# A change to a kernel

A Trainium2 kernel in Tile. Each change is traced through the code before it is run; then its result is given, and at the end why.

## The inputs

From the reference program:

~~~python
D_MODEL = 2048
BATCH = 1
SEQ = 256
DEPTH = 1
A_HEADS = 8
A_HEAD_DIM = 128
A_WIDTH = A_HEADS * A_HEAD_DIM
MOBA_BLOCK = 256
MOBA_TOPK = 3
MOBA_QBLOCK = 64
R_HEADS = 4
R_QK_DIM = 256
R_V_DIM = 512
R_QK_WIDTH = R_HEADS * R_QK_DIM
R_V_WIDTH = R_HEADS * R_V_DIM
R_CHUNK = 256
_FF_RAW = -(-8 * D_MODEL // 3)
D_FF = -(-_FF_RAW // 256) * 256
EPS = 1e-6
SEQ_ALIGN = 256
kernel_name = "moba_retention_gated_hybrid"
_drawn_inputs = setup_inputs
def setup_inputs(seed: int = 0) -> dict:
    key = jax.random.key(seed)
    ks = jax.random.split(key, 12)
    _, in_cols = _split_points()
    f32 = jnp.float32
    def w(k, shape, fan_in):
        return jax.random.normal(k, shape, f32) * (fan_in ** -0.5)
    def gain(k, shape):
        return 1.0 + 0.02 * jax.random.normal(k, shape, f32)
    return {
        "x": jax.random.normal(ks[0], (BATCH, SEQ, D_MODEL), f32),
        "w_in": w(ks[1], (DEPTH, D_MODEL, in_cols), D_MODEL),
        "w_o_attn": w(ks[2], (DEPTH, A_WIDTH, D_MODEL), A_WIDTH),
        "w_o_ret": w(ks[3], (DEPTH, R_V_WIDTH, D_MODEL), R_V_WIDTH),
        "w_out": w(ks[4], (DEPTH, D_MODEL, D_MODEL), D_MODEL),
        "q_norm": gain(ks[5], (DEPTH, A_HEAD_DIM)),
        "k_norm": gain(ks[6], (DEPTH, A_HEAD_DIM)),
        "norm_mix": gain(ks[7], (DEPTH, D_MODEL)),
        "norm_ffn": gain(ks[8], (DEPTH, D_MODEL)),
        "w_ffn_in": w(ks[9], (DEPTH, D_MODEL, 2 * D_FF), D_MODEL),
        "w_ffn_out": w(ks[10], (DEPTH, D_FF, D_MODEL), D_FF),
    }
def setup_inputs(seed=0):
    import zlib
    import numpy as np
    out = dict(_drawn_inputs(seed))
    spreads = {}
    factors = {'q_norm': 8.0, 'k_norm': 8.0, 'norm_mix': 3.675, 'norm_ffn': 4.09}
    for name, (base, spread) in spreads.items():
        noise = np.random.default_rng([zlib.crc32(name.encode()), seed]).standard_normal(out[name].shape)
        drawn = base * np.exp(spread * noise) if base else spread * noise
        out[name] = __import__('jax').numpy.asarray(drawn.astype(out[name].dtype))
    for name, factor in factors.items():
        out[name] = (out[name] * factor).astype(out[name].dtype)
    return out
~~~

## The kernel

This version passes the check below.

~~~python
import math
from contextlib import ExitStack
import concourse.bass as bass
import concourse.tile as tile
from concourse import mybir
from concourse._compat import with_exitstack
from concourse.masks import make_identity
F32 = mybir.dt.float32
F32R = mybir.dt.float32r
AF = mybir.ActivationFunctionType
ALU = mybir.AluOpType
AX = mybir.AxisListType
PSUM = bass.MemoryType.PSUM
P = 128
S = 256
NB = S // P
D = 2048
NK = D // P
NC = 512
AH, AD = 8, 128
RH, RD, RV = 4, 256, 512
FF = 5632
NJ = FF // NC
NF = FF // P
EPS = 1e-6
FAR = 1e30
LOAD_KT = 4
FIRST = 4
WARM = 9
SPLIT_KT = 2
LOAD_AHEAD = 8
SPLIT_AHEAD = 3
@with_exitstack
def hybrid_layer_kernel(ctx, tc, xt, x, w_in, w_oa, w_or, w_out, qg, kg, gm, gf, w_fi, w_fo, out):
    nc = tc.nc
    const = ctx.enter_context(tc.tile_pool(name="const", bufs=1))
    big = ctx.enter_context(tc.tile_pool(name="big", bufs=1))
    wp = ctx.enter_context(tc.tile_pool(name="wp", bufs=1))
    ep = ctx.enter_context(tc.tile_pool(name="ep", bufs=1))
    sp = ctx.enter_context(tc.tile_pool(name="sp", bufs=1))
    ps = ctx.enter_context(tc.tile_pool(name="ps", bufs=1, space=PSUM))
    count = [0]
    def nm(s):
        count[0] += 1
        return f"{s}_{count[0]}"
    def unit(dt=F32R, shape=(P, 2048)):
        return big.tile(list(shape), dt, tag="u", bufs=14, name=nm("u"))
    def pair():
        return ep.tile([P, NB, NC], F32, tag="e", bufs=6, name=nm("e"))
    def small(w):
        return sp.tile([P, w], F32, tag="s", bufs=24, name=nm("s"))
    def bank():
        return ps.tile([P, NC], F32, tag="sd", bufs=4, name=nm("sd"))
    def split(hi, lo, src, scale=None):
        if scale is None:
            nc.scalar.activation(hi, src, AF.Copy)
            nc.vector.tensor_tensor(lo, src, hi, op=ALU.subtract)
        else:
            nc.scalar.activation(hi, src, AF.Copy, scale=scale)
            nc.vector.scalar_tensor_tensor(lo, src, scale, hi, op0=ALU.mult, op1=ALU.subtract)
    def mm3(o, lhs, rhs, start=True, stop=True):
        (lh, ll), (rh, rl) = lhs, rhs
        nc.tensor.matmul(o, lh, rh, start=start, stop=False)
        nc.tensor.matmul(o, lh, rl, start=False, stop=False)
        nc.tensor.matmul(o, ll, rh, start=False, stop=stop)
    def rsqrt(a, w):
        r = small(w)
        t = small(w)
        nc.scalar.activation(r, a, AF.Sqrt)
        nc.vector.reciprocal(r, r)
        nc.vector.tensor_tensor(t, r, r, op=ALU.mult)
        nc.vector.tensor_tensor(t, t, a, op=ALU.mult)
        nc.vector.tensor_scalar(t, t, -0.5, 1.5, op0=ALU.mult, op1=ALU.add)
        nc.vector.tensor_tensor(r, r, t, op=ALU.mult)
        return r
    chunks = []
    groups = []
    def add_chunk(w, cols, kts, lhs, evac, before=None):
        ci = len(chunks)
        chunks.append(dict(w=w, cols=cols, kts=kts, lhs=lhs, evac=evac, before=before))
        j = 0
        while j < len(kts):
            n = 1 if ci == 0 and j < FIRST else SPLIT_KT
            i = j - j % LOAD_KT
            groups.append(dict(c=ci, first=(j == 0), last=(j + n >= len(kts)), load=i, off=j - i, n=n, j=j))
            j += n
    raws = {}
    def emit_load(g):
        G = groups[g]
        C = chunks[G["c"]]
        key = (G["c"], G["load"])
        if key in raws:
            return
        kts = C["kts"][G["load"]:G["load"] + LOAD_KT]
        t = wp.tile([P, LOAD_KT, NC], F32, tag="raw", bufs=3, name=nm("raw"))
        step = groups[g]["n"] if G["c"] == 0 else LOAD_KT
        for k in range(0, len(kts), step):
            kk = kts[k:k + step]
            n = len(kk)
            c0 = 0
            for a, ln in C["cols"]:
                src = C["w"][kk[0] * P:(kk[0] + n) * P, a:a + ln].rearrange("(k p) n -> p k n", p=P)
                nc.sync.dma_start(t[:, k:k + n, c0:c0 + ln], src)
                c0 += ln
            if G["c"] == 0:
                load_xt(G["load"] + k, n)
        raws[key] = t
    parts = {}
    def emit_split(g):
        G = groups[g]
        t = raws[(G["c"], G["load"])]
        hi = wp.tile([P, SPLIT_KT, NC], F32R, tag="hi", bufs=SPLIT_AHEAD + 1, name=nm("wh"))
        lo = wp.tile([P, SPLIT_KT, NC], F32R, tag="lo", bufs=SPLIT_AHEAD + 1, name=nm("wl"))
        n = G["n"]
        split(hi[:, 0:n, :], lo[:, 0:n, :], t[:, G["off"]:G["off"] + n, :])
        parts[g] = (hi, lo)
    acc = {}
    def emit_mm(g):
        G = groups[g]
        C = chunks[G["c"]]
        if G["first"]:
            acc[G["c"]] = [ps.tile([P, NC], F32, tag="pm", bufs=4, name=nm("pm")) for _ in range(NB)]
        hi, lo = parts.pop(g)
        n = G["n"]
        for b in range(NB):
            o = acc[G["c"]][b]
            bs = slice(b * P, (b + 1) * P)
            for i in range(n):
                lh, ll = C["lhs"](C["kts"][G["j"] + i])
                mm3(o, (lh[:, bs], ll[:, bs]), (hi[:, i, :], lo[:, i, :]),
                    start=G["first"] and i == 0, stop=G["last"] and i == n - 1)
    jobs = []
    now = [0]
    def later(d, fn, *a):
        count[0] += 1
        jobs.append((now[0] + d, count[0], fn, a))
    def run_jobs(upto):
        while True:
            due = [j for j in jobs if j[0] <= upto]
            if not due:
                return
            j = min(due, key=lambda j: j[:2])
            jobs.remove(j)
            j[2](*j[3])
    g_mix = const.tile([P, NK], F32, name="g_mix")
    g_ffn = const.tile([P, NK], F32, name="g_ffn")
    nc.gpsimd.dma_start(g_mix, gm)
    zero = const.tile([P, NC], mybir.dt.bfloat16, name="zero")
    nc.vector.memset(zero, 0.0)
    warm = small(4)
    nc.scalar.activation(warm, zero[:, 0:4], AF.Copy)
    wb = bank()
    for _ in range(WARM):
        nc.tensor.matmul(wb, zero[:, 0:P], zero, start=True, stop=True)
    xtv = xt.rearrange("p (k s) -> p k s", s=S)
    hT = [(unit(shape=(P, 8, S)), unit(shape=(P, 8, S))) for _ in range(2)]
    xraw = {}
    def load_xt(kt, n):
        if kt % 4 == 0:
            xraw[kt // 4] = pair().rearrange("p b (k s) -> p (b k) s", s=S)
        nc.sync.dma_start(xraw[kt // 4][:, kt % 4:kt % 4 + n, :], xtv[:, kt:kt + n, :])
    def split_xt(kt):
        h, l = hT[kt // 8]
        split(h[:, kt % 8, :], l[:, kt % 8, :], xraw[kt // 4][:, kt % 4, :], scale=g_mix[:, kt:kt + 1])
    def lhs_h(kt):
        h, l = hT[kt // 8]
        return h[:, kt % 8, :], l[:, kt % 8, :]
    ident = const.tile([P, P], F32, name="ident")
    rel = const.tile([P, 3 * P], F32, name="rel")
    dec = const.tile([P, RH, S], F32, name="dec")
    gqk = const.tile([P, 2], F32, name="gqk")
    rstd = const.tile([P, NB], F32, name="rstd")
    rstd_q = const.tile([P, NB], F32, name="rstd_q")
    rstd_n = const.tile([P, NB], F32, name="rstd_n")
    rstd_c = const.tile([P, NB], F32, name="rstd_c")
    rstd2 = const.tile([P, NB], F32, name="rstd2")
    ss = const.tile([P, NB], F32, name="ss")
    ss2 = const.tile([P, NB, 4], F32, name="ss2")
    def build_consts():
        nc.gpsimd.dma_start(g_ffn, gf)
        nc.gpsimd.dma_start(gqk[:, 0:1], qg)
        nc.gpsimd.dma_start(gqk[:, 1:2], kg)
        make_identity(nc, ident)
        nc.gpsimd.iota(rel[:, 0:P], pattern=[[-1, P]], base=0, channel_multiplier=1, allow_small_or_imprecise_dtypes=True)
        nc.gpsimd.iota(rel[:, P:3 * P], pattern=[[-1, 2 * P]], base=P, channel_multiplier=1, allow_small_or_imprecise_dtypes=True)
        nc.gpsimd.affine_select(out=rel[:, 0:P], in_=rel[:, 0:P], compare_op=ALU.is_ge, fill=FAR, base=0,
                                pattern=[[-1, P]], channel_multiplier=1)
        nc.gpsimd.affine_select(out=rel[:, P:3 * P], in_=rel[:, P:3 * P], compare_op=ALU.is_ge, fill=FAR, base=P,
                                pattern=[[-1, 2 * P]], channel_multiplier=1)
        d = pair()[:, 0, 0:S]
        nc.gpsimd.iota(d, pattern=[[1, S]], base=0, channel_multiplier=-1, allow_small_or_imprecise_dtypes=True)
        for h in range(RH):
            nc.scalar.activation(dec[:, h, :], d, AF.Exp, scale=math.log(1.0 - 2.0 ** (-5.0 - h)))
            nc.gpsimd.affine_select(out=dec[:, h, :], in_=dec[:, h, :], compare_op=ALU.is_ge, fill=0.0, base=0,
                                    pattern=[[1, S]], channel_multiplier=-1)
    xrow = {}
    def load_x():
        for b in range(NB):
            xrow[b] = unit(F32)
            nc.sync.dma_start(xrow[b], x[b * P:(b + 1) * P, :])
    def stats():
        for b in range(NB):
            t = unit(F32)
            nc.scalar.activation(t, xrow[b], AF.Square, accum_out=ss[:, b:b + 1])
        a = small(NB)
        nc.vector.tensor_scalar(a, ss, 1.0 / D, EPS, op0=ALU.mult, op1=ALU.add)
        r = rsqrt(a, NB)
        nc.vector.tensor_copy(rstd, r)
        nc.vector.tensor_scalar(rstd_q, r, AD ** -0.5, None, op0=ALU.mult)
        nc.vector.tensor_tensor(rstd_n, r, r, op=ALU.mult)
        nc.vector.tensor_scalar(rstd_c, rstd_n, RD ** -0.5, None, op0=ALU.mult)
        nc.vector.tensor_scalar(rstd_n, rstd_n, 1.0 / AD, None, op0=ALU.mult)
        xrow.clear()
        nc.gpsimd.tensor_tensor(gqk[:, 0:1], gqk[:, 0:1], gqk[:, 1:2], op=ALU.mult)
    def split4(hi, lo, src, scale, i):
        k = slice(2 * i, 2 * i + 2)
        if isinstance(scale, list):
            for j in (2 * i, 2 * i + 1):
                split(hi[:, j, :], lo[:, j, :], src[:, j, :], scale[j])
        else:
            split(hi[:, k, :], lo[:, k, :], src[:, k, :], scale)
    def transposed(d, tok, hi, lo, scale=None):
        raw = pair().rearrange("p b (k s) -> p (b k) s", s=S)
        for f in range(4):
            later(d + f, transposed_rows, tok, raw, f)
        for i in range(2):
            later(d + 4 + i, split4, hi, lo, raw, scale, i)
    def transposed_rows(tok, raw, f):
        o = raw[f * 32:(f + 1) * 32].rearrange("p k (b q t) -> p b k q t", b=NB, t=32)
        for q in range(4):
            i = tok[q * 32:(q + 1) * 32].rearrange("p b (k f) -> p b k f", f=P)
            nc.vector.transpose(o[:, :, :, q, :], i[:, :, :, f * 32:(f + 1) * 32])
    oaT = [unit(shape=(P, AH, S)) for _ in range(2)]
    def lhs_oa(kt):
        return oaT[0][:, kt, :], oaT[1][:, kt, :]
    att = {}
    def ev_qk(a, is_k):
        def f(pm):
            A = att.setdefault(a, {})
            tok = pair()
            ssq = small(NB * 4)
            for b in range(NB):
                nc.scalar.activation(tok[:, b, :], pm[b], AF.Copy)
            q2 = pair()
            nc.vector.tensor_tensor(q2, tok, tok, op=ALU.mult)
            nc.vector.tensor_reduce(ssq, q2.rearrange("p b (h d) -> p (b h) d", d=AD), axis=AX.X, op=ALU.add)
            for b in range(NB):
                nc.vector.tensor_scalar(ssq[:, b * 4:(b + 1) * 4], ssq[:, b * 4:(b + 1) * 4],
                                        rstd_n[:, b:b + 1], EPS, op0=ALU.mult, op1=ALU.add)
            r = rsqrt(ssq, NB * 4)
            rr = sp.tile([P, NB * 4], F32, tag="rr", bufs=4, name=nm("rr"))
            for b in range(NB):
                nc.vector.tensor_scalar(rr[:, b * 4:(b + 1) * 4], r[:, b * 4:(b + 1) * 4],
                                        (rstd if is_k else rstd_q)[:, b:b + 1], None, op0=ALU.mult)
            if is_k:
                t3 = tok.rearrange("p b (h d) -> p (b h) d", d=AD)
                nc.vector.tensor_tensor(t3, t3, rr.unsqueeze(2).to_broadcast([P, NB * 4, AD]), op=ALU.mult)
            else:
                A["rq"] = rr
            u = unit(shape=(P, 2, 4, S))
            A["k" if is_k else "q"] = u
            transposed(3 if is_k else 2, tok, u[:, 0], u[:, 1], gqk[:, 0:1] if is_k else None)
        return f
    def ev_va(a):
        def f(pm):
            A = att[a]
            u = unit(shape=(P, 2, NB, NC))
            for b in range(NB):
                split(u[:, 0, b, :], u[:, 1, b, :], pm[b], rstd[:, b:b + 1])
            A["v"] = u
            for h in range(4):
                later(2 + 2 * h, att_scores, a, h)
        return f
    def att_scores(a, h):
        A = att[a]
        hh = a * 4 + h
        e = pair()
        bias = e[:, 0, 0:3 * P]
        nc.gpsimd.tensor_scalar(bias, rel, -(0.5 ** (hh + 1)), None, op0=ALU.mult)
        q, k = A["q"], A["k"]
        t = bank()
        for b in range(NB):
            o = t[:, b * P:b * P + (b + 1) * P]
            mm3(o, (q[:, 0, h, b * P:(b + 1) * P], q[:, 1, h, b * P:(b + 1) * P]),
                (k[:, 0, h, 0:(b + 1) * P], k[:, 1, h, 0:(b + 1) * P]))
        p = e[:, 1, 0:3 * P]
        mx = small(2)
        sm = small(2)
        for b in range(NB):
            c = slice(b * P, b * P + (b + 1) * P)
            nc.vector.scalar_tensor_tensor(p[:, c], t[:, c], A["rq"][:, b * 4 + h:b * 4 + h + 1], bias[:, c],
                                           op0=ALU.mult, op1=ALU.add)
            nc.vector.tensor_reduce(mx[:, b:b + 1], p[:, c], axis=AX.X, op=ALU.max)
        nc.vector.tensor_scalar(mx, mx, -1.0, None, op0=ALU.mult)
        for b in range(NB):
            c = slice(b * P, b * P + (b + 1) * P)
            nc.scalar.activation(p[:, c], p[:, c], AF.Exp, bias=mx[:, b:b + 1], accum_out=sm[:, b:b + 1])
        nc.vector.reciprocal(sm, sm)
        for b in range(NB):
            c = slice(b * P, b * P + (b + 1) * P)
            nc.vector.tensor_scalar(p[:, c], p[:, c], sm[:, b:b + 1], None, op0=ALU.mult)
        later(4, att_t, a, h, p)
    def att_t(a, h, p):
        t = bank()
        for i, c in enumerate((0, 1, 2)):
            nc.tensor.transpose(t[:, i * P:(i + 1) * P], p[:, c * P:(c + 1) * P], ident)
        pt = [sp.tile([P, 3 * P], F32R, tag="pt", bufs=4, name=nm("pt")) for _ in range(2)]
        split(pt[0], pt[1], t[:, 0:3 * P])
        later(2, att_pv, a, h, pt)
    def att_pv(a, h, pt):
        v = att[a]["v"]
        hs = slice(h * AD, (h + 1) * AD)
        t = bank()
        mm3(t[:, 0:S], (v[:, 0, 0, hs], v[:, 1, 0, hs]), (pt[0][:, 0:S], pt[1][:, 0:S]), stop=False)
        mm3(t[:, P:S], (v[:, 0, 1, hs], v[:, 1, 1, hs]), (pt[0][:, S:3 * P], pt[1][:, S:3 * P]), start=False)
        hh = a * 4 + h
        split(oaT[0][:, hh, :], oaT[1][:, hh, :], t[:, 0:S])
    orT = {}
    def lhs_or(kt):
        h, l = orT[kt // 8]
        return h[:, kt % 8, :], l[:, kt % 8, :]
    ret = {}
    def ev_rqk(h):
        def f(pm):
            R = ret.setdefault(h, {})
            tok = pair()
            for b in range(NB):
                nc.scalar.activation(tok[:, b, :], pm[b], AF.Copy)
            u = unit(shape=(P, 2, 4, S))
            R["qk"] = u
            transposed(2, tok, u[:, 0], u[:, 1])
        return f
    def ev_rv(h):
        def f(pm):
            R = ret[h]
            u = unit(shape=(P, 2, NB, NC))
            for b in range(NB):
                split(u[:, 0, b, :], u[:, 1, b, :], pm[b])
            R["v"] = u
            later(1, ret_inner, h)
        return f
    def ret_inner(h):
        u = ret[h]["qk"]
        t = bank()
        for j in range(NB):
            o = t[:, 0:S] if j == 0 else t[:, S:S + P]
            for d in range(2):
                mm3(o, (u[:, 0, 2 + d, j * P:(j + 1) * P], u[:, 1, 2 + d, j * P:(j + 1) * P]),
                    (u[:, 0, d, j * P:S], u[:, 1, d, j * P:S]), start=(d == 0), stop=(d == 1))
        p = pair()[:, 0, 0:3 * P]
        for j in range(NB):
            c = slice(0, S) if j == 0 else slice(S, S + P)
            nc.vector.scalar_tensor_tensor(p[:, c], t[:, c], rstd_c[:, j:j + 1], dec[:, h, 0:S - j * P],
                                           op0=ALU.mult, op1=ALU.mult)
        pt = [sp.tile([P, 3 * P], F32R, tag="pt", bufs=4, name=nm("pt")) for _ in range(2)]
        split(pt[0], pt[1], p)
        later(2, ret_out, h, pt)
    def ret_out(h, pt):
        v = ret[h]["v"]
        y = pair()
        st = small(NB * 6)
        mv = sp.tile([P, NB, 2], F32, tag="mv", bufs=4, name=nm("mv"))
        for b in range(NB):
            t = bank()
            for j in range(b + 1):
                c = slice(b * P, (b + 1) * P) if j == 0 else slice(S, S + P)
                mm3(t, (pt[0][:, c], pt[1][:, c]), (v[:, 0, j, :], v[:, 1, j, :]), start=(j == 0), stop=(j == b))
            e = y[:, b, :]
            nc.scalar.activation(e, t, AF.Copy, scale=rstd[:, b:b + 1])
            nc.vector.bn_stats(st[:, b * 6:(b + 1) * 6], e)
            nc.vector.bn_aggr(mv[:, b, :], st[:, b * 6:(b + 1) * 6])
        va = small(NB)
        nc.vector.tensor_scalar(va, mv[:, :, 1], EPS, None, op0=ALU.add)
        r = rsqrt(va, NB)
        for b in range(NB):
            nc.vector.tensor_scalar(y[:, b, :], y[:, b, :], mv[:, b, 0:1], r[:, b:b + 1], op0=ALU.subtract, op1=ALU.mult)
        ret[h]["y"] = y
    def ev_gr(h):
        def f(pm):
            y = ret[h]["y"]
            t = pair()
            for b in range(NB):
                nc.scalar.activation(t[:, b, :], pm[b], AF.Silu, scale=rstd[:, b:b + 1])
            nc.vector.tensor_tensor(y, y, t, op=ALU.mult)
            if h % 2 == 0:
                orT[h // 2] = [unit(shape=(P, 8, S)) for _ in range(2)]
            hi, lo = orT[h // 2]
            k = slice(h % 2 * 4, h % 2 * 4 + 4)
            transposed(2, y, hi[:, k, :], lo[:, k, :])
        return f
    gates = {}
    def ev_gate(n, which):
        def f(pm):
            t = pair()
            for b in range(NB):
                nc.scalar.activation(t[:, b, :], pm[b], AF.Sigmoid, scale=rstd[:, b:b + 1])
            gates[n, which] = t
        return f
    def ev_o(n, which):
        def f(pm):
            t = gates[n, which]
            for b in range(NB):
                nc.vector.tensor_tensor(t[:, b, :], pm[b], t[:, b, :], op=ALU.mult)
            if which == "r":
                ta = gates.pop((n, "a"))
                gates.pop((n, "r"))
                nc.vector.tensor_tensor(t, t, ta, op=ALU.add)
                if n % 2 == 0:
                    mT[n // 2] = [unit(shape=(P, 8, S)) for _ in range(2)]
                hi, lo = mT[n // 2]
                k = slice(n % 2 * 4, n % 2 * 4 + 4)
                transposed(0 if n == 3 else 2, t, hi[:, k, :], lo[:, k, :])
        return f
    mT = {}
    def lhs_m(kt):
        h, l = mT[kt // 8]
        return h[:, kt % 8, :], l[:, kt % 8, :]
    x1T = {}
    x1 = {}
    def before_out():
        for i in range(2):
            x1[i] = unit(F32, (P, NB, 2 * NC))
            nc.sync.dma_start(x1[i], x[:, i * 2 * NC:(i + 1) * 2 * NC].rearrange("(b p) n -> p b n", p=P))
    def x1_cols(n):
        return x1[n // 2][:, :, n % 2 * NC:(n % 2 + 1) * NC]
    def ev_out(n):
        def f(pm):
            xc = x1_cols(n)
            t = pair()
            for b in range(NB):
                nc.vector.tensor_tensor(xc[:, b, :], pm[b], xc[:, b, :], op=ALU.add)
                nc.scalar.activation(t[:, b, :], xc[:, b, :], AF.Square, accum_out=ss2[:, b, n:n + 1])
            if n % 2 == 0:
                x1T[n // 2] = [unit(shape=(P, 8, S)) for _ in range(2)]
            hi, lo = x1T[n // 2]
            k = slice(n % 2 * 4, n % 2 * 4 + 4)
            transposed(0 if n == 3 else 2, xc, hi[:, k, :], lo[:, k, :], [g_ffn[:, n * 4 + j:n * 4 + j + 1] for j in range(4)])
            if n == 3:
                a = small(NB)
                nc.vector.tensor_reduce(a, ss2, axis=AX.X, op=ALU.add)
                nc.vector.tensor_scalar(a, a, 1.0 / D, EPS, op0=ALU.mult, op1=ALU.add)
                r = rsqrt(a, NB)
                nc.vector.tensor_copy(rstd2, r)
        return f
    def lhs_x1(kt):
        h, l = x1T[kt // 8]
        return h[:, kt % 8, :], l[:, kt % 8, :]
    hid = {}
    sil = {}
    def ev_g(j):
        def f(pm):
            t = pair()
            for b in range(NB):
                nc.scalar.activation(t[:, b, :], pm[b], AF.Silu, scale=rstd2[:, b:b + 1])
            sil[j] = t
        return f
    def ev_u(j):
        def f(pm):
            t = sil.pop(j)
            for b in range(NB):
                nc.vector.scalar_tensor_tensor(t[:, b, :], pm[b], rstd2[:, b:b + 1], t[:, b, :], op0=ALU.mult, op1=ALU.mult)
            if j % 2 == 0:
                hid[j // 2] = [unit(shape=(P, 8, S)) for _ in range(2)]
            hi, lo = hid[j // 2]
            k = slice(j % 2 * 4, j % 2 * 4 + 4)
            transposed(2, t, hi[:, k, :], lo[:, k, :])
        return f
    def lhs_hid(kt):
        h, l = hid[kt // 8]
        return h[:, kt % 8, :], l[:, kt % 8, :]
    def ev_fo(n, final):
        def f(pm):
            xc = x1_cols(n)
            t = pair() if final else xc
            for b in range(NB):
                nc.vector.tensor_tensor(t[:, b, :], pm[b], xc[:, b, :], op=ALU.add)
                if final:
                    nc.sync.dma_start(out[b * P:(b + 1) * P, n * NC:(n + 1) * NC], t[:, b, :])
        return f
    K = list(range(NK))
    one = lambda a: [(a, NC)]
    for a in range(2):
        add_chunk(w_in, one(a * NC), K, lhs_h, ev_qk(a, False))
        add_chunk(w_in, one(1024 + a * NC), K, lhs_h, ev_qk(a, True))
        add_chunk(w_in, one(2048 + a * NC), K, lhs_h, ev_va(a))
    for h in range(RH):
        add_chunk(w_in, [(3072 + h * RD, RD), (4096 + h * RD, RD)], K, lhs_h, ev_rqk(h))
        add_chunk(w_in, one(5120 + h * RV), K, lhs_h, ev_rv(h))
        add_chunk(w_in, one(7168 + h * RV), K, lhs_h, ev_gr(h))
    for n in range(4):
        add_chunk(w_in, one(9216 + n * NC), K, lhs_h, ev_gate(n, "a"))
        add_chunk(w_in, one(11264 + n * NC), K, lhs_h, ev_gate(n, "r"))
        add_chunk(w_oa, one(n * NC), list(range(AH)), lhs_oa, ev_o(n, "a"))
        add_chunk(w_or, one(n * NC), K, lhs_or, ev_o(n, "r"))
    for n in range(4):
        add_chunk(w_out, one(n * NC), K, lhs_m, ev_out(n), before=before_out if n == 0 else None)
    HALF = 6
    for j0, j1 in ((0, HALF), (HALF, NJ)):
        for j in range(j0, j1):
            add_chunk(w_fi, one(j * NC), K, lhs_x1, ev_g(j))
            add_chunk(w_fi, one(FF + j * NC), K, lhs_x1, ev_u(j))
        for n in range(4):
            add_chunk(w_fo, one(n * NC), list(range(4 * j0, 4 * j1)), lhs_hid, ev_fo(n, j1 == NJ))
    NG = len(groups)
    for g in range(NG + SPLIT_AHEAD):
        for gg in range(g, min(g + LOAD_AHEAD, NG)):
            emit_load(gg)
        if g < NG and groups[g]["c"] == 0:
            for i in range(groups[g]["n"]):
                split_xt(groups[g]["j"] + i)
        if g == 5:
            build_consts()
        if g == 7:
            load_x()
        if g == 11:
            stats()
        if g < NG:
            emit_split(g)
        m = g - SPLIT_AHEAD
        if m < 0:
            continue
        now[0] = m
        G = groups[m]
        C = chunks[G["c"]]
        if G["first"] and C["before"]:
            C["before"]()
        emit_mm(m)
        if G["last"]:
            C["evac"](acc.pop(G["c"]))
        run_jobs(m)
    assert not jobs
def kernel(x, w_in, w_o_attn, w_o_ret, w_out, q_norm, k_norm, norm_mix, norm_ffn, w_ffn_in, w_ffn_out):
    import numpy as np
    import concourse.bacc as bacc
    from concourse.bass_utils import run_bass_kernel_spmd
    c = np.ascontiguousarray
    x2 = np.asarray(x)[0]
    arrays = {
        "xt": c(x2.T.reshape(NK, P, S).transpose(1, 0, 2).reshape(P, NK * S)),
        "x": c(x2),
        "w_in": c(np.asarray(w_in)[0]),
        "w_oa": c(np.asarray(w_o_attn)[0]),
        "w_or": c(np.asarray(w_o_ret)[0]),
        "w_out": c(np.asarray(w_out)[0]),
        "qg": c(np.asarray(q_norm).reshape(AD, 1)),
        "kg": c(np.asarray(k_norm).reshape(AD, 1)),
        "gm": c(np.asarray(norm_mix).reshape(NK, P).T),
        "gf": c(np.asarray(norm_ffn).reshape(NK, P).T),
        "w_fi": c(np.asarray(w_ffn_in)[0]),
        "w_fo": c(np.asarray(w_ffn_out)[0]),
    }
    nc = bacc.Bacc("TRN2", target_bir_lowering=False, num_devices=1)
    args = [nc.dram_tensor(f"in_{k}", a.shape, mybir.dt.from_np(a.dtype), kind="ExternalInput").ap()
            for k, a in arrays.items()]
    args.append(nc.dram_tensor("out_0", (S, D), F32, kind="ExternalOutput").ap())
    with tile.TileContext(nc) as tc:
        hybrid_layer_kernel(tc, *args)
    r = run_bass_kernel_spmd(nc, [{f"in_{k}": a for k, a in arrays.items()}], core_ids=[0])
    return r.results[0]["out_0"].reshape(1, S, D)
~~~

## The check

Each version is built for the chip and then run in the instruction-level simulator with its race detector on. The run must end, and the outputs must be finite and agree with the reference within bounds. A version can fail by a data race, a semaphore race, a deadlock, NaN or inf, wrong values, a read of memory that it has not written, or a refusal by the build. The simulator fills memory that was never written with NaN and refuses most reads of bytes that still belong to an earlier tile. Tile gives a tile its slot at its first write; tiles of one tag take their slots in the order in which the code first writes them, while other ready work may be reordered; a deadlock over slots is found when the kernel is built. The race detector takes semaphore waits and drains, with what follows from them, as order. Queue order serves between TensorE's matmuls and transposes, except in the row-tile case below; on another engine it does not order a compute instruction's write after an earlier compute instruction's read, whatever the distance. It also counts as data races, when nothing orders them, two engines on one PSUM bank and 32-partition quadrant, reads included; two matmuls from different row tiles of one tiling mode into one bank and quadrant; and two Pool instructions in which different Q7 cores both read or both write the same 16 partitions, the cores being counted from each operand's start partition. A wait on an engine's compute instruction covers its earlier compute instructions. Most reads of SBUF or PSUM bytes last written under another tensor's name are refused, padding included.

## Change 1, to the kernel above

~~~diff
--- before.py
+++ after.py
@@ -25,6 +25,8 @@
 EPS = 1e-6
 FAR = 1e30
 LOAD_KT = 4
+PARTS = (3, 3, 3, 2)
+PLAIN = (1, 3, 5, 7, 9)
 FIRST = 4
 WARM = 9
 SPLIT_KT = 2
@@ -38,6 +40,8 @@
     wp = ctx.enter_context(tc.tile_pool(name="wp", bufs=1))
     ep = ctx.enter_context(tc.tile_pool(name="ep", bufs=1))
     sp = ctx.enter_context(tc.tile_pool(name="sp", bufs=1))
+    att_scope = ExitStack()
+    at = att_scope.enter_context(tc.tile_pool(name="at", bufs=1))
     ps = ctx.enter_context(tc.tile_pool(name="ps", bufs=1, space=PSUM))
     count = [0]
     def nm(s):
@@ -46,7 +50,7 @@
     def unit(dt=F32R, shape=(P, 2048)):
         return big.tile(list(shape), dt, tag="u", bufs=14, name=nm("u"))
     def pair():
-        return ep.tile([P, NB, NC], F32, tag="e", bufs=6, name=nm("e"))
+        return ep.tile([P, NB, NC], F32, tag="e", bufs=5, name=nm("e"))
     def small(w):
         return sp.tile([P, w], F32, tag="s", bufs=24, name=nm("s"))
     def bank():
@@ -73,62 +77,135 @@
         nc.vector.tensor_scalar(t, t, -0.5, 1.5, op0=ALU.mult, op1=ALU.add)
         nc.vector.tensor_tensor(r, r, t, op=ALU.mult)
         return r
-    chunks = []
     groups = []
-    def add_chunk(w, cols, kts, lhs, evac, before=None):
-        ci = len(chunks)
-        chunks.append(dict(w=w, cols=cols, kts=kts, lhs=lhs, evac=evac, before=before))
+    raws = {}
+    def raw_tile(key):
+        raws[key] = wp.tile([P, LOAD_KT, NC], F32, tag="raw", bufs=3, name=nm("raw"))
+        return raws[key]
+    def wparts():
+        return [wp.tile([P, SPLIT_KT, NC], F32R, tag=x, bufs=SPLIT_AHEAD + 1, name=nm("w" + x)) for x in ("hi", "lo")]
+    def rows(w, kts, a, ln):
+        return w[kts[0] * P:(kts[0] + len(kts)) * P, a:a + ln].rearrange("(k p) n -> p k n", p=P)
+    def plain(w, cols, kts, lhs, evac, before=None):
+        ci = nm("c")
+        st = {}
+        begin = not groups
+        out_groups = []
+        def load(i):
+            if (ci, i) in raws:
+                return
+            t = raw_tile((ci, i))
+            step = 1 if begin and i < FIRST else SPLIT_KT if begin else LOAD_KT
+            n_all = len(kts[i:i + LOAD_KT])
+            for k in range(0, n_all, step):
+                kk = kts[i + k:i + min(k + step, n_all)]
+                c0 = 0
+                for a, ln in cols:
+                    nc.sync.dma_start(t[:, k:k + len(kk), c0:c0 + ln], rows(w, kk, a, ln))
+                    c0 += ln
+                if begin:
+                    load_xt(kk[0], len(kk))
+        def split_(j, n):
+            if begin:
+                for k in range(n):
+                    split_xt(j + k)
+            hi, lo = st[j] = wparts()
+            o = j % LOAD_KT
+            split(hi[:, 0:n, :], lo[:, 0:n, :], raws[ci, j - o][:, o:o + n, :])
+        def mm(j, n):
+            if j == 0:
+                if before:
+                    before()
+                st["acc"] = [ps.tile([P, NC], F32, tag="pm", bufs=4, name=nm("pm")) for _ in range(NB)]
+            hi, lo = st.pop(j)
+            for b in range(NB):
+                bs = slice(b * P, (b + 1) * P)
+                for i in range(n):
+                    lh, ll = lhs(kts[j + i])
+                    mm3(st["acc"][b], (lh[:, bs], ll[:, bs]), (hi[:, i, :], lo[:, i, :]),
+                        start=j + i == 0, stop=j + i == len(kts) - 1)
+            if j + n == len(kts):
+                evac(st.pop("acc"))
         j = 0
         while j < len(kts):
-            n = 1 if ci == 0 and j < FIRST else SPLIT_KT
-            i = j - j % LOAD_KT
-            groups.append(dict(c=ci, first=(j == 0), last=(j + n >= len(kts)), load=i, off=j - i, n=n, j=j))
+            n = 1 if begin and j < FIRST else SPLIT_KT
+            out_groups.append((lambda i=j - j % LOAD_KT: load(i), lambda j=j, n=n: split_(j, n), lambda j=j, n=n: mm(j, n)))
             j += n
-    raws = {}
-    def emit_load(g):
-        G = groups[g]
-        C = chunks[G["c"]]
-        key = (G["c"], G["load"])
-        if key in raws:
-            return
-        kts = C["kts"][G["load"]:G["load"] + LOAD_KT]
-        t = wp.tile([P, LOAD_KT, NC], F32, tag="raw", bufs=3, name=nm("raw"))
-        step = groups[g]["n"] if G["c"] == 0 else LOAD_KT
-        for k in range(0, len(kts), step):
-            kk = kts[k:k + step]
-            n = len(kk)
-            c0 = 0
-            for a, ln in C["cols"]:
-                src = C["w"][kk[0] * P:(kk[0] + n) * P, a:a + ln].rearrange("(k p) n -> p k n", p=P)
-                nc.sync.dma_start(t[:, k:k + n, c0:c0 + ln], src)
-                c0 += ln
-            if G["c"] == 0:
-                load_xt(G["load"] + k, n)
-        raws[key] = t
-    parts = {}
-    def emit_split(g):
-        G = groups[g]
-        t = raws[(G["c"], G["load"])]
-        hi = wp.tile([P, SPLIT_KT, NC], F32R, tag="hi", bufs=SPLIT_AHEAD + 1, name=nm("wh"))
-        lo = wp.tile([P, SPLIT_KT, NC], F32R, tag="lo", bufs=SPLIT_AHEAD + 1, name=nm("wl"))
-        n = G["n"]
-        split(hi[:, 0:n, :], lo[:, 0:n, :], t[:, G["off"]:G["off"] + n, :])
-        parts[g] = (hi, lo)
-    acc = {}
-    def emit_mm(g):
-        G = groups[g]
-        C = chunks[G["c"]]
-        if G["first"]:
-            acc[G["c"]] = [ps.tile([P, NC], F32, tag="pm", bufs=4, name=nm("pm")) for _ in range(NB)]
-        hi, lo = parts.pop(g)
-        n = G["n"]
-        for b in range(NB):
-            o = acc[G["c"]][b]
-            bs = slice(b * P, (b + 1) * P)
-            for i in range(n):
-                lh, ll = C["lhs"](C["kts"][G["j"] + i])
-                mm3(o, (lh[:, bs], ll[:, bs]), (hi[:, i, :], lo[:, i, :]),
-                    start=G["first"] and i == 0, stop=G["last"] and i == n - 1)
+        return out_groups
+    def strassen(w, ca, cb, evac):
+        ci = nm("c")
+        st = {}
+        k1 = lambda kk: kk // 2 * 4 + kk % 2
+        out_groups = []
+        def sd():
+            return ps.tile([P, NC], F32, tag="sd", bufs=4, name=nm("sd"))
+        def pm():
+            return ps.tile([P, NC], F32, tag="pm", bufs=4, name=nm("pm"))
+        def first_load(i):
+            if (ci, i) in raws:
+                return
+            t = raw_tile((ci, i))
+            for n in range(2):
+                nc.sync.dma_start(t[:, 2 * n:2 * n + 2, :], rows(w, [k1(4 * i + 2 * n), 0], ca, NC))
+        def first_split(i, n):
+            hi, lo = st["f", i, n] = wparts()
+            split(hi, lo, raws[ci, i][:, 2 * n:2 * n + 2, :])
+        def first_mm(i, n):
+            if i == 0 and n == 0:
+                st["X"] = pm()
+            hi, lo = st.pop(("f", i, n))
+            for k in range(2):
+                kk = 4 * i + 2 * n + k
+                mm3(st["X"], lhs_s("A11", kk), (hi[:, k, :], lo[:, k, :]), start=kk == 0, stop=kk == NK // 2 - 1)
+            if i == 1 and n == 1:
+                st["c"] = pair()
+                nc.scalar.activation(st["c"][:, 0, :], st["X"], AF.Copy)
+        def load(kk):
+            if (ci, "m", kk) in raws:
+                return
+            t = raw_tile((ci, "m", kk))
+            for slots, c in ((slice(0, 4, 3), ca), (slice(1, 3), cb)):
+                r = k1(kk) * P
+                nc.sync.dma_start(t[:, slots, :], w[r:r + 3 * P, c:c + NC].rearrange("(k p) n -> p k n", p=P)[:, 0:3:2, :])
+        def split_(kk, g):
+            t = raws[ci, "m", kk]
+            hi, lo = st[kk, g] = wparts()
+            if g == 0:
+                nc.vector.tensor_tensor(t[:, 0:2, :], t[:, 0:3:2, :], t[:, 1:2, :].to_broadcast([P, 2, NC]), op=ALU.add)
+                split(hi, lo, t[:, 2:4, :])
+            elif g == 1:
+                split(hi, lo, t[:, 0:2, :])
+                nc.vector.tensor_tensor(t[:, 0, :], t[:, 0, :], t[:, 2, :], op=ALU.add)
+                nc.vector.tensor_tensor(t[:, 1, :], t[:, 0, :], t[:, 3, :], op=ALU.add)
+            else:
+                split(hi, lo, t[:, 0:2, :])
+        def mm(kk, g):
+            if kk == 0 and g == 0:
+                for x in "YTWZ":
+                    st[x] = sd()
+                st["V"] = pm()
+            hi, lo = st.pop((kk, g))
+            todo = ((("S4", "T"), ("A12", "Y")), (("S1", "W"), ("S3", "V")), (("S2", "X"), ("A22", "Z")))[g]
+            for i, (a, x) in enumerate(todo):
+                mm3(st[x], lhs_s(a, kk), (hi[:, i, :], lo[:, i, :]), start=kk == 0 and x != "X", stop=kk == NK // 2 - 1)
+            if kk == NK // 2 - 1 and g == 2:
+                evac(st)
+        for i in range(2):
+            for n in range(2):
+                out_groups.append((lambda i=i: first_load(i), lambda i=i, n=n: first_split(i, n), lambda i=i, n=n: first_mm(i, n)))
+        for kk in range(NK // 2):
+            for g in range(3):
+                out_groups.append((lambda kk=kk: load(kk), lambda kk=kk, g=g: split_(kk, g), lambda kk=kk, g=g: mm(kk, g)))
+        return out_groups
+    def mixed(a, b):
+        r = []
+        k = 0
+        for i, g in enumerate(a):
+            r.append(g)
+            while k < len(b) and (k + 1) * len(a) <= (i + 1) * len(b):
+                r.append(b[k])
+                k += 1
+        return r + b[k:]
     jobs = []
     now = [0]
     def later(d, fn, *a):
@@ -165,9 +242,9 @@
     def lhs_h(kt):
         h, l = hT[kt // 8]
         return h[:, kt % 8, :], l[:, kt % 8, :]
-    ident = const.tile([P, P], F32, name="ident")
-    rel = const.tile([P, 3 * P], F32, name="rel")
-    dec = const.tile([P, RH, S], F32, name="dec")
+    ident = at.tile([P, P], F32, name="ident")
+    rel = at.tile([P, 3 * P], F32, name="rel")
+    dec = at.tile([P, RH, S], F32, name="dec")
     gqk = const.tile([P, 2], F32, name="gqk")
     rstd = const.tile([P, NB], F32, name="rstd")
     rstd_q = const.tile([P, NB], F32, name="rstd_q")
@@ -219,12 +296,26 @@
                 split(hi[:, j, :], lo[:, j, :], src[:, j, :], scale[j])
         else:
             split(hi[:, k, :], lo[:, k, :], src[:, k, :], scale)
-    def transposed(d, tok, hi, lo, scale=None):
+    def transposed(d, tok, hi, lo, scale=None, sums=None):
         raw = pair().rearrange("p b (k s) -> p (b k) s", s=S)
         for f in range(4):
             later(d + f, transposed_rows, tok, raw, f)
+        if sums is not None:
+            later(d + 4, sum_forms, raw, scale, *sums)
+            scale = None
         for i in range(2):
             later(d + 4 + i, split4, hi, lo, raw, scale, i)
+    def sum_forms(raw, scale, hi, lo):
+        for k in range(4):
+            nc.scalar.activation(raw[:, k, :], raw[:, k, :], AF.Copy, scale=scale[k])
+        f = pair().rearrange("p b (f k s) -> p (b f) k s", f=2, s=P)
+        a11, a21 = raw[:, 0:2, 0:P], raw[:, 0:2, P:S]
+        a12, a22 = raw[:, 2:4, 0:P], raw[:, 2:4, P:S]
+        nc.vector.tensor_tensor(f[:, 0], a21, a22, op=ALU.subtract)
+        nc.vector.tensor_tensor(f[:, 2], a11, a21, op=ALU.subtract)
+        nc.vector.tensor_tensor(f[:, 1], f[:, 0], a11, op=ALU.subtract)
+        nc.vector.tensor_tensor(f[:, 3], f[:, 1], a12, op=ALU.add)
+        split(hi, lo, f)
     def transposed_rows(tok, raw, f):
         o = raw[f * 32:(f + 1) * 32].rearrange("p k (b q t) -> p b k q t", b=NB, t=32)
         for q in range(4):
@@ -304,7 +395,7 @@
         t = bank()
         for i, c in enumerate((0, 1, 2)):
             nc.tensor.transpose(t[:, i * P:(i + 1) * P], p[:, c * P:(c + 1) * P], ident)
-        pt = [sp.tile([P, 3 * P], F32R, tag="pt", bufs=4, name=nm("pt")) for _ in range(2)]
+        pt = [at.tile([P, 3 * P], F32R, tag="pt", bufs=4, name=nm("pt")) for _ in range(2)]
         split(pt[0], pt[1], t[:, 0:3 * P])
         later(2, att_pv, a, h, pt)
     def att_pv(a, h, pt):
@@ -352,7 +443,7 @@
             c = slice(0, S) if j == 0 else slice(S, S + P)
             nc.vector.scalar_tensor_tensor(p[:, c], t[:, c], rstd_c[:, j:j + 1], dec[:, h, 0:S - j * P],
                                            op0=ALU.mult, op1=ALU.mult)
-        pt = [sp.tile([P, 3 * P], F32R, tag="pt", bufs=4, name=nm("pt")) for _ in range(2)]
+        pt = [at.tile([P, 3 * P], F32R, tag="pt", bufs=4, name=nm("pt")) for _ in range(2)]
         split(pt[0], pt[1], p)
         later(2, ret_out, h, pt)
     def ret_out(h, pt):
@@ -434,7 +525,10 @@
                 x1T[n // 2] = [unit(shape=(P, 8, S)) for _ in range(2)]
             hi, lo = x1T[n // 2]
             k = slice(n % 2 * 4, n % 2 * 4 + 4)
-            transposed(0 if n == 3 else 2, xc, hi[:, k, :], lo[:, k, :], [g_ffn[:, n * 4 + j:n * 4 + j + 1] for j in range(4)])
+            if n % 2 == 0:
+                sT[n // 2] = [unit(shape=(P, 2, 4, 2, P)) for _ in range(2)]
+            transposed(0 if n == 3 else 2, xc, hi[:, k, :], lo[:, k, :], [g_ffn[:, n * 4 + j:n * 4 + j + 1] for j in range(4)],
+                       sums=[t[:, n % 2] for t in sT[n // 2]])
             if n == 3:
                 a = small(NB)
                 nc.vector.tensor_reduce(a, ss2, axis=AX.X, op=ALU.add)
@@ -445,7 +539,14 @@
     def lhs_x1(kt):
         h, l = x1T[kt // 8]
         return h[:, kt % 8, :], l[:, kt % 8, :]
+    sT = {}
+    def lhs_s(which, kk):
+        if which[0] == "S":
+            return [t[:, kk // 2 % 2, int(which[1]) - 1, kk % 2, :] for t in sT[kk // 4]]
+        b, h = int(which[1]) - 1, int(which[2]) - 1
+        return [t[:, b * P:(b + 1) * P] for t in lhs_x1(kk // 2 * 4 + 2 * h + kk % 2)]
     hid = {}
+    extra = []
     sil = {}
     def ev_g(j):
         def f(pm):
@@ -459,15 +560,34 @@
             t = sil.pop(j)
             for b in range(NB):
                 nc.vector.scalar_tensor_tensor(t[:, b, :], pm[b], rstd2[:, b:b + 1], t[:, b, :], op0=ALU.mult, op1=ALU.mult)
-            if j % 2 == 0:
-                hid[j // 2] = [unit(shape=(P, 8, S)) for _ in range(2)]
-            hi, lo = hid[j // 2]
-            k = slice(j % 2 * 4, j % 2 * 4 + 4)
-            transposed(2, t, hi[:, k, :], lo[:, k, :])
+            hidden(j, t)
+        return f
+    def hidden(j, t):
+        if j % 3 == 2:
+            hid[j] = extra[0].tile([P, 2, 4, S], F32R, tag="h", bufs=2, name=nm("h"))
+        else:
+            hid[j] = unit(shape=(P, 2, 4, S))
+        transposed(2, t, hid[j][:, 0], hid[j][:, 1])
+    def ev_gu(j):
+        def f(st):
+            c = st["c"]
+            sl = pair()
+            h = pair()
+            nc.scalar.activation(c[:, 1, :], st["X"], AF.Copy)
+            nc.vector.tensor_tensor(sl[:, 0, :], st["Y"], c[:, 0, :], op=ALU.add)
+            nc.scalar.activation(sl[:, 0, :], sl[:, 0, :], AF.Silu, scale=rstd2[:, 0:1])
+            nc.vector.tensor_tensor(h[:, 1, :], st["V"], c[:, 1, :], op=ALU.add)
+            nc.vector.tensor_tensor(c[:, 1, :], st["W"], c[:, 1, :], op=ALU.subtract)
+            nc.vector.tensor_tensor(sl[:, 1, :], st["Z"], h[:, 1, :], op=ALU.add)
+            nc.scalar.activation(sl[:, 1, :], sl[:, 1, :], AF.Silu, scale=rstd2[:, 1:2])
+            nc.vector.tensor_tensor(h[:, 0, :], st["T"], c[:, 1, :], op=ALU.add)
+            nc.vector.tensor_tensor(h[:, 1, :], st["W"], h[:, 1, :], op=ALU.subtract)
+            for b in range(NB):
+                nc.vector.scalar_tensor_tensor(h[:, b, :], h[:, b, :], rstd2[:, b:b + 1], sl[:, b, :], op0=ALU.mult, op1=ALU.mult)
+            hidden(j, h)
         return f
     def lhs_hid(kt):
-        h, l = hid[kt // 8]
-        return h[:, kt % 8, :], l[:, kt % 8, :]
+        return hid[kt // 4][:, 0, kt % 4, :], hid[kt // 4][:, 1, kt % 4, :]
     def ev_fo(n, final):
         def f(pm):
             xc = x1_cols(n)
@@ -480,34 +600,39 @@
     K = list(range(NK))
     one = lambda a: [(a, NC)]
     for a in range(2):
-        add_chunk(w_in, one(a * NC), K, lhs_h, ev_qk(a, False))
-        add_chunk(w_in, one(1024 + a * NC), K, lhs_h, ev_qk(a, True))
-        add_chunk(w_in, one(2048 + a * NC), K, lhs_h, ev_va(a))
+        groups += plain(w_in, one(a * NC), K, lhs_h, ev_qk(a, False))
+        groups += plain(w_in, one(1024 + a * NC), K, lhs_h, ev_qk(a, True))
+        groups += plain(w_in, one(2048 + a * NC), K, lhs_h, ev_va(a))
     for h in range(RH):
-        add_chunk(w_in, [(3072 + h * RD, RD), (4096 + h * RD, RD)], K, lhs_h, ev_rqk(h))
-        add_chunk(w_in, one(5120 + h * RV), K, lhs_h, ev_rv(h))
-        add_chunk(w_in, one(7168 + h * RV), K, lhs_h, ev_gr(h))
+        groups += plain(w_in, [(3072 + h * RD, RD), (4096 + h * RD, RD)], K, lhs_h, ev_rqk(h))
+        groups += plain(w_in, one(5120 + h * RV), K, lhs_h, ev_rv(h))
+        groups += plain(w_in, one(7168 + h * RV), K, lhs_h, ev_gr(h))
     for n in range(4):
-        add_chunk(w_in, one(9216 + n * NC), K, lhs_h, ev_gate(n, "a"))
-        add_chunk(w_in, one(11264 + n * NC), K, lhs_h, ev_gate(n, "r"))
-        add_chunk(w_oa, one(n * NC), list(range(AH)), lhs_oa, ev_o(n, "a"))
-        add_chunk(w_or, one(n * NC), K, lhs_or, ev_o(n, "r"))
+        groups += plain(w_in, one(9216 + n * NC), K, lhs_h, ev_gate(n, "a"))
+        groups += plain(w_in, one(11264 + n * NC), K, lhs_h, ev_gate(n, "r"))
+        groups += plain(w_oa, one(n * NC), list(range(AH)), lhs_oa, ev_o(n, "a"))
+        groups += plain(w_or, one(n * NC), K, lhs_or, ev_o(n, "r"))
     for n in range(4):
-        add_chunk(w_out, one(n * NC), K, lhs_m, ev_out(n), before=before_out if n == 0 else None)
-    HALF = 6
-    for j0, j1 in ((0, HALF), (HALF, NJ)):
-        for j in range(j0, j1):
-            add_chunk(w_fi, one(j * NC), K, lhs_x1, ev_g(j))
-            add_chunk(w_fi, one(FF + j * NC), K, lhs_x1, ev_u(j))
+        groups += plain(w_out, one(n * NC), K, lhs_m, ev_out(n), before=before_out if n == 0 else None)
+    n_mix = len(groups)
+    j0 = 0
+    fo = []
+    for p in PARTS + (0,):
+        heavy, light = [], list(fo)
+        for j in range(j0, j0 + p):
+            if j in PLAIN:
+                light += plain(w_fi, one(j * NC), K, lhs_x1, ev_g(j)) + plain(w_fi, one(FF + j * NC), K, lhs_x1, ev_u(j))
+            else:
+                heavy += strassen(w_fi, j * NC, FF + j * NC, ev_gu(j))
+        groups += mixed(heavy, light)
+        fo = []
         for n in range(4):
-            add_chunk(w_fo, one(n * NC), list(range(4 * j0, 4 * j1)), lhs_hid, ev_fo(n, j1 == NJ))
+            fo += plain(w_fo, one(n * NC), list(range(4 * j0, 4 * (j0 + p))), lhs_hid, ev_fo(n, j0 + p == NJ))
+        j0 += p
     NG = len(groups)
     for g in range(NG + SPLIT_AHEAD):
         for gg in range(g, min(g + LOAD_AHEAD, NG)):
-            emit_load(gg)
-        if g < NG and groups[g]["c"] == 0:
-            for i in range(groups[g]["n"]):
-                split_xt(groups[g]["j"] + i)
+            groups[gg][0]()
         if g == 5:
             build_consts()
         if g == 7:
@@ -515,18 +640,15 @@
         if g == 11:
             stats()
         if g < NG:
-            emit_split(g)
+            groups[g][1]()
         m = g - SPLIT_AHEAD
         if m < 0:
             continue
         now[0] = m
-        G = groups[m]
-        C = chunks[G["c"]]
-        if G["first"] and C["before"]:
-            C["before"]()
-        emit_mm(m)
-        if G["last"]:
-            C["evac"](acc.pop(G["c"]))
+        if m == n_mix - 8:
+            att_scope.close()
+            extra.append(ctx.enter_context(tc.tile_pool(name="extra", bufs=1)))
+        groups[m][2]()
         run_jobs(m)
     assert not jobs
 def kernel(x, w_in, w_o_attn, w_o_ret, w_out, q_norm, k_norm, norm_mix, norm_ffn, w_ffn_in, w_ffn_out):
~~~

### Trace

1. Hunks in order.
- Constants: `PARTS`, `PLAIN` added.
- Pools: new SBUF pool `at` under `att_scope`. Tag `e` goes from 6 to 5 slots.
- Scheduling: `add_chunk`/`emit_*` become `plain` (triples load, split, mm), `strassen` and `mixed`. Tags `raw`, `hi`, `lo`, `pm`, `sd` keep their counts.
- `ident`, `rel`, `dec`, `pt` move to `at`.
- `transposed` gains `sums`, and `sum_forms` writes the new `sT` units. `lhs_s` reads `x1T` and `sT`.
- `hid` becomes one tile per j, every third from pool `extra`. `ev_gu` is new.
- Driver: groups are built by `mixed`. `at` is closed and `extra` opened at `m == n_mix - 8`.

2. Space in bytes per partition. `big` 14×8192 = 114688. `wp` 24576+16384+16384 = 57344. `ep` 5×4096 = 20480. `sp` without `pt` is 24×64 + 128 + 128 = 1792. `const` is about 1408. `at` 512+1536+4096+4×1536 = 12288. gives the last term; the sum is 208000 against about 208 KiB. After the close, `extra` is 2×8192 = 16384, giving 212096, the same as the old layout (`e` with 6 slots, `pt` in `sp`). It fits. `ident`, `dec` and `pt` have their last uses in attention and retention, far before the last w_out chunk, so the close comes after them.

3. PSUM. `strassen` holds X and V in `pm` and Y, T, W, Z in `sd`; a plain chunk holds two more `pm`. That is 4+4 = 8 banks. Earlier `sd` users have finished by then. X resumes with `start=kk == 0 and x != "X"`, so on the chip it adds onto A11·B11 after the copy to `c[:, 0, :]`. The Trainium skill's PSUM page says the last-matmul flag has no effect and that bits stay set until the next first-matmul flag in that bank, and the slot is not shared, so on the chip the sum continues.

4. Are the signs of the fast product right? Slots 0,3 hold B11, B21 and 1,2 hold B12, B22. Row bound: k1(7) = 13, 13+3 = 16 tiles = 2048, inside. `split_` makes t0 = B11+B12 and t1 = B22+B12, then t0 = B11+B12+B22 and t1 = that+B21. Forms: S1 = A21−A22, S2 = A21−A22−A11, S3 = A11−A21, S4 = S2+A12. With X = A11·B11+S2·t0, the expected results are C11 = A11B11+Y, C21 = X+V+Z, C12 = T+W−X and C22 = W−X−V. `ev_gu` computes exactly these, with one PSUM input per Vector instruction. In `split_`, slot 1 is read at the same index at which it is written, after the slot 0 pass. The algebra closes.

5. Units at `ev_out(2)`: mT 4, x1 2, x1T 4, sT 4 = 14 of 14. After mT is freed, two unit `hid` tiles per part, over two overlapping parts, take the four left. This closes. For tag `e`, attention peaks at `e` for h1, h2 plus `tok` and `q2` = 4. The first chunk holds four `xraw` plus `d` = 5. The FFN holds at most h, raw, t, raw, c = 5. No cycle is found.

6. Who writes `x1T` before the first read by `strassen`? Let m0 = n_mix − 1, the last w_out group. Its mm calls `evac`, hence `ev_out(3)`, with `now[0]` = m0. `transposed(0 if n == 3 ...)` schedules rows at m0..m0+3, then `later(d + 4, sum_forms, ...)` at m0+4, and `later(d + 4 + i, split4, ...)` at m0+4 (k tiles 12, 13) and m0+5 (14, 15).

7. The driver line order is `groups[m][2]()` and then `run_jobs(m)`. Jobs due at m0+4 are therefore issued after the matmuls of group m0+4.

8. Which group is m0+4? In the first part p = 3: j = 0 and 2 are heavy, 28 groups each, so 56; j = 1 is light, 16 groups. `mixed` emits a light one when (k+1)·56 ≤ (i+1)·16. For i = 0, 1, 2 the right side is 16, 32, 48, so none; at i = 3 it is 64, so b0 follows a3. Groups m0+1..m0+4 are a0, a1, a2, a3.

9. a3 is `first_mm(1, 1)`: kk = 4+2+k = 6, 7. `lhs_s("A11", 6)` calls `lhs_x1(6//2*4 + 0 + 0)` = `lhs_x1(12)`, that is `x1T[1]` index 4, and kk = 7 reads index 5. Their only writer is `split4` with i = 0 on `hi[:, 4:8]`, due at m0+4 and issued after this matmul. Is there an earlier writer? `ev_out(2)` writes indices 0 to 3 only. So the matmul reads hi and lo slices of a tile whose slot is assigned but whose bytes at 4 and 5 are not yet written. Tile records the later split as a write after this read, which keeps the order wrong. The old code met tile 12 only at the seventh group of a chunk (j = 12), m0+7, after the split.

10. Do a0..a2 close? They read tiles 0,1; 4,5; 8,9. Tiles 8, 9 come from n = 2, whose evac at m0−8 with d = 2 ends at m0−8+7 = m0−1. They close. The first `sT` read, at a4 or later, takes kk = 0 and is written long before. `sum_forms` for n = 3 at m0+4 precedes its reads at kk = 6.

11. A second place of the same kind is the fo of part 0 in part 1. Number the first part's positions 0..71: a55 is 70 and b15 is 71. b15's `ev_u(1)` calls `hidden(1)` with `transposed(2, ...)`, so its splits are at 77 and 78. Part 1 has heavy j = 4 with 28 groups, and light 24+32 = 56, so two light per heavy: a0 72, b0 73, b1 74, a1 75, b2 76, b3 77. b2 takes kts 4, 5, which is `hid[1]`, at 76, before the split at 77; b3 takes 6, 7 at 77, before 78. `hid[1]` has no write at all yet. kts 8, 9 at 79 follow the splits of `hid[2]` (76, 77) and close.

12. Ranking. Step 9 is met first in program order and step 11 is the same kind; both follow from the emission order and hold on every schedule. The slot of `x1T[1]` was used by other units earlier in the kernel, so indices 4, 5 still belong to an earlier tile and the simulator refuses the read. Space, banks, signs and slot counts do not fail first. The forecast is a read of bytes not yet written, or of another tile's data.

Verdict before the run: it reads memory that it has not written, or goes out of bounds (chance of passing: 4 in 100).

### Result

The version read memory that it had not written, or went out of bounds.

~~~text
RuntimeError: Attempt to read data for sbuf tensor u_1229_6227 (id: 921) accessed memory that's potentially conflicting with
  - u_677_3113 (line 51, id: 474)
~~~

## Why change 1 failed

Another version passed the same check. Against the failing version (the hunks that bear on the fault; 3 others are left out):

~~~diff
--- before.py
+++ after.py
@@ -197,15 +198,16 @@
             for g in range(3):
                 out_groups.append((lambda kk=kk: load(kk), lambda kk=kk, g=g: split_(kk, g), lambda kk=kk, g=g: mm(kk, g)))
         return out_groups
-    def mixed(a, b):
-        r = []
+    def mixed(a, b, lead, tail):
+        r = b[:lead]
         k = 0
+        b, end = b[lead:len(b) - tail], b[len(b) - tail:]
         for i, g in enumerate(a):
             r.append(g)
             while k < len(b) and (k + 1) * len(a) <= (i + 1) * len(b):
                 r.append(b[k])
                 k += 1
-        return r + b[k:]
+        return r + b[k:] + end
     jobs = []
     now = [0]
     def later(d, fn, *a):
@@ -618,13 +620,13 @@
     j0 = 0
     fo = []
     for p in PARTS + (0,):
-        heavy, light = [], list(fo)
+        heavy, light = [], []
         for j in range(j0, j0 + p):
             if j in PLAIN:
                 light += plain(w_fi, one(j * NC), K, lhs_x1, ev_g(j)) + plain(w_fi, one(FF + j * NC), K, lhs_x1, ev_u(j))
             else:
                 heavy += strassen(w_fi, j * NC, FF + j * NC, ev_gu(j))
-        groups += mixed(heavy, light)
+        groups += mixed(heavy, light + fo, 8 if j0 == 0 else 0, 8 if j0 + p == NJ and p else 0)
         fo = []
         for n in range(4):
             fo += plain(w_fo, one(n * NC), list(range(4 * j0, 4 * (j0 + p))), lhs_hid, ev_fo(n, j0 + p == NJ))
~~~

The first Strassen group list follows the last w_out chunk directly. With m0 = n_mix − 1, `ev_out(3)` runs `transposed(0 ...)`, so `split4` for i = 0 is due at m0+4. The loop issues `groups[m][2]()` before `run_jobs(m)`. `mixed` places a0 to a3 at m0+1 to m0+4, since 1·56 ≤ (i+1)·16 first holds at i = 3. a3 is `first_mm(1, 1)`, with kk = 6, 7. `lhs_s("A11", 6)` and `lhs_s("A11", 7)` therefore read `x1T[1]` indices 4 and 5 before `split4` writes them.

Counting the names `nm` and `later` hand out gives 1229 for the hi tile of `x1T[1]`, as in the message. `u_677` is an earlier tile of tag `u`.

The deciding rule is the message's: the simulator refuses most reads of bytes still belonging to an earlier tile, this matmul's among them. The code supplies the order.

In the passing kernel a chunk reads tile 12 only in its seventh group, m0+7.

The repair's `r = b[:lead]`, with lead 8, puts a plain chunk first, so a3 comes at m0+12. This cures the order. A chip would multiply stale bytes, because the matmul is issued before the split; the code settles that harm (not run).

The trace in hindsight. The forecast was right. Step 9 decided it, resting on the counts of steps 6 to 8, which recount correctly: 56 and 16 groups, a3 at m0+4, tiles 12 and 13. The message settles which read was refused first: `u_1229` is `x1T[1]`, not `hid[1]`. Step 11's second fault recounts too, with reads at 76 and 77 and splits at 77 and 78; the passing version lacks it, since `light + fo` puts the plain chunks first. Three more places of this kind, a read ahead of its split, were missed in the failing version. Part 2's `fo` in part 3 reads `hid[7]` six and seven groups after `ev_u(7)`, and its splits are issued after those very matmuls. The p = 0 part's `fo` reads `hid[9]` right after `ev_u(9)`, whose splits come six and seven groups later. It also reads `hid[10]` three and four groups after `ev_u(9)`, each read one group before its split. The order `light + fo` removes the first two and the `tail` of 8 the last.

To carry over. When a change reorders work whose operands are written by delayed jobs, number the groups around each seam and compare each operand's write job with its first read, counting that jobs run after the group's matmul.
